# A change to a kernel

A Trainium2 kernel in raw Bass. Each change is traced through the code before it is run; then its result is given, and at the end why.

## The inputs

From the reference program:

~~~python
D_MODEL = 2048
BATCH = 1
SEQ = 256
DEPTH = 2
CHUNK = 64
N_MIXERS = 2
N_FOX = (DEPTH + 1) // 2
N_RWKV = DEPTH // 2
FOX_HEADS = 16
FOX_HEAD_DIM = D_MODEL // FOX_HEADS
Q_BLOCK = 128
RWKV_HEAD_DIM = 64
RWKV_HEADS = D_MODEL // RWKV_HEAD_DIM
DECAY_LORA = 96
AAA_LORA = 96
GATE_LORA = 256
D_FF = 5632
CONV_WIDTH = 3
NORM_EPS = 1e-6
GN_EPS = 64e-5
kernel_name = "hybrid_fox_rwkv7_convffn_adaln"
_drawn_inputs = setup_inputs
def setup_inputs(seed: int = 0) -> dict:
    key = jax.random.key(seed)
    ks = jax.random.split(key, 32)
    D, F, H, N = D_MODEL, D_FF, FOX_HEADS, RWKV_HEAD_DIM
    nrm = lambda k, shape, s: jax.random.normal(k, shape, jnp.float32) * s
    return {
        "x": nrm(ks[0], (BATCH, SEQ, D), 1.0),
        "c": nrm(ks[1], (BATCH, D), 1.0),
        "mod_w": nrm(ks[2], (DEPTH, D, 6 * D), 0.5 * D ** -0.5),
        "mod_b": nrm(ks[3], (DEPTH, 6 * D), 0.01),
        "norm_g": 1.0 + nrm(ks[4], (DEPTH, 4, D), 0.05),
        "fox_w_in": nrm(ks[5], (N_FOX, D, 3 * D + H), D ** -0.5),
        "fox_b_f": jax.random.uniform(ks[6], (N_FOX, H), jnp.float32, 1.0, 5.0),
        "fox_w_out": nrm(ks[7], (N_FOX, D, D), D ** -0.5),
        "rwkv_mu": jax.random.uniform(ks[8], (N_RWKV, 6, D), jnp.float32),
        "rwkv_w0": jax.random.uniform(ks[9], (N_RWKV, D), jnp.float32, -6.0, -1.0),
        "rwkv_w1": nrm(ks[10], (N_RWKV, D, DECAY_LORA), D ** -0.5),
        "rwkv_w2": nrm(ks[11], (N_RWKV, DECAY_LORA, D), 0.1 * DECAY_LORA ** -0.5),
        "rwkv_a0": nrm(ks[12], (N_RWKV, D), 0.1),
        "rwkv_a1": nrm(ks[13], (N_RWKV, D, AAA_LORA), D ** -0.5),
        "rwkv_a2": nrm(ks[14], (N_RWKV, AAA_LORA, D), 0.1 * AAA_LORA ** -0.5),
        "rwkv_g1": nrm(ks[15], (N_RWKV, D, GATE_LORA), D ** -0.5),
        "rwkv_g2": nrm(ks[16], (N_RWKV, GATE_LORA, D), GATE_LORA ** -0.5),
        "rwkv_k_k": 0.85 + nrm(ks[17], (N_RWKV, D), 0.05),
        "rwkv_k_a": 1.0 + nrm(ks[18], (N_RWKV, D), 0.05),
        "rwkv_r_k": nrm(ks[19], (N_RWKV, RWKV_HEADS, N), 0.1),
        "rwkv_w_r": nrm(ks[20], (N_RWKV, D, D), D ** -0.5),
        "rwkv_w_k": nrm(ks[21], (N_RWKV, D, D), D ** -0.5),
        "rwkv_w_v": nrm(ks[22], (N_RWKV, D, D), D ** -0.5),
        "rwkv_w_o": nrm(ks[23], (N_RWKV, D, D), D ** -0.5),
        "rwkv_gn_w": 1.0 + nrm(ks[24], (N_RWKV, D), 0.05),
        "rwkv_gn_b": nrm(ks[25], (N_RWKV, D), 0.01),
        "ffn_w_in": nrm(ks[26], (DEPTH, D, 2 * F), D ** -0.5),
        "ffn_conv_w": nrm(ks[27], (DEPTH, CONV_WIDTH, 2 * F), CONV_WIDTH ** -0.5),
        "ffn_conv_b": nrm(ks[28], (DEPTH, 2 * F), 0.01),
        "ffn_w_out": nrm(ks[29], (DEPTH, F, D), F ** -0.5),
    }
def setup_inputs(seed=0):
    import zlib
    import numpy as np
    out = dict(_drawn_inputs(seed))
    spreads = {}
    factors = {'rwkv_w1': 8.0,
     'rwkv_w2': 8.0,
     'rwkv_a0': 4.289,
     'rwkv_a1': 4.235,
     'rwkv_a2': 4.248,
     'rwkv_gn_w': 4.083,
     'rwkv_gn_b': 8.0,
     'ffn_conv_b': 8.0}
    for name, (base, spread) in spreads.items():
        noise = np.random.default_rng([zlib.crc32(name.encode()), seed]).standard_normal(out[name].shape)
        drawn = base * np.exp(spread * noise) if base else spread * noise
        out[name] = __import__('jax').numpy.asarray(drawn.astype(out[name].dtype))
    for name, factor in factors.items():
        out[name] = (out[name] * factor).astype(out[name].dtype)
    return out
~~~

## The kernel

This version passes the check below. Parts that the changes do not touch are left out, as marked.

~~~python
import math
from contextlib import ExitStack
import numpy as np
import concourse.bass as bass
from concourse import mybir
F32 = mybir.dt.float32
F32R = mybir.dt.float32r
I32 = mybir.dt.int32
ALU = mybir.AluOpType
ACT = mybir.ActivationFunctionType
AX_X = mybir.AxisListType.X
ds = bass.ds
P = 128
D = 2048
S = 256
FF = 5632
KT = D // P
FT = FF // P
TT = S // P
SLAB = 256
# ... lines 21 to 23 left out
HD = 64
CH = S // HD
NR, NH = 4, 4
PIECE_KT = 4
NORM_EPS, GN_EPS = 1e-6, 64e-5
# ... lines 29 to 35 stand in the diff
C_MU = 448
C_CONVW = 544
C_CONVB = C_CONVW + 6 * 2 * FT
C_ALL = C_CONVB + 2 * 2 * FT
MODT = 96
# ... lines 41 to 69 left out
class Phase:
# ... lines 71 to 73 left out
    def __init__(self, iters, pattern, early=0, gemv=0):
# ... lines 75 to 77 left out
        self.iters, self.pattern = iters, pattern
# ... lines 79 to 96 left out
    def raw(self, k):
        ring, n = self.place[k]
        return ring * NR + (self.ring0[ring] + n) % NR
    def landed(self, i, k):
        ring, n = self.place[k]
        return i * (16 * len(self.rings[ring]) // NR) + 16 * ((self.ring0[ring] + n) // NR + 1)
# ... lines 103 to 121 left out
    def inc(self, name):
        n = self.next - len(self.first)
        due = self.first[self.next] if n < 0 else self.names[n % len(self.names)]
        assert due == name, (due, name)
        self.next += 1
        return self.sem, 1
    def at(self, name, i=0):
        if name in self.first:
            return self.sem, self.first.index(name) + 1
        return self.sem, i * len(self.names) + (len(self.first) + self.names.index(name) + 1)
# ... lines 132 to 134 left out
def at_start(i, n):
    return isinstance(i, int) and i == 0 and n <= 0
# ... lines 137 to 143 left out
def trunk(nc, a, out):
    Phase.raw_count = Phase.weight_count = Phase.unit_count = 0
    Phase.ring_count, Phase.holder = [0, 0], {}
    ph_mod = Phase(4, "Mm" * (KT // 2))
    ph_fox = Phase(8, "WW" + spread(10, KT, "M"), early=2)
    ph_fox_out = Phase(2, "WWWW" + spread(12, KT, "M"), early=4)
    ph_up = [None, None]
    ph_down = [None, None]
    ph_up[0] = Phase(UP_GROUPS, "WWWW" + spread(UP_GROUP * 8 - 6, KT, "M") + "WW", early=4)
    ph_up_rest = Phase(UP_ITERS - UP_GROUPS * UP_GROUP, "W" * 8)
# ... lines 154 to 165 stand in the diff
        def sem(name):
            return ctx.enter_context(nc.semaphore(name))
        top = nc.sbuf_usable_end
        base = (nc.sbuf_base + 31) // 32 * 32
        O_X = base
        O_XS = O_X + 4 * KT * S
        O_RAW = O_XS + 8 * KT * S
        O_HI = O_RAW + NR * 4096
        O_LO = O_HI + NH * 4096
        O_ACT = O_LO + NH * 4096
        O_SMALL = O_ACT + 8 * FT * S
        def at(name, offset, shape, dt=F32):
            n = 4
            for s in shape[1:]:
                n *= s
            return nc.alloc_sbuf_tensor_at(name, shape, dt, offset=offset), offset + n
        def take(region, name, shape, dt=F32):
            region[0] = (region[0] + 31) // 32 * 32
            t, region[0] = at(name, region[0], shape, dt)
            assert region[0] <= region[1], (name, region)
            return t
        x, _ = at("x", O_X, [P, KT, S])
        xs, _ = at("xs", O_XS, [P, KT, 2, S], F32R)
        y, _ = at("y", O_XS, [P, KT, S])
        sq, _ = at("sq", O_XS + 4 * KT * S, [P, KT, S])
        raw, _ = at("raw", O_RAW, [P, NR, 1024])
        whi, _ = at("whi", O_HI, [P, NH, 4, SLAB], F32R)
        wlo, _ = at("wlo", O_LO, [P, NH, 4, SLAB], F32R)
        act, _ = at("act", O_ACT, [P, FT, 2, S], F32R)
        small = [O_SMALL, top]
        col = take(small, "col", [P, C_ALL])
        con = take(small, "con", [P, K_MAIN])
        mod = take(small, "mod", [P, 2 * MODT])
        cact = take(small, "cact", [P, KT])
        cexp = take(small, "cexp", [P, KT])
        ncol = take(small, "ncol", [P, KT])
        hka = take(small, "hka", [P, KT])
        hw0 = take(small, "hw0", [P, 2, KT])
        omu = take(small, "omu", [P, 6 * KT])
        pcol = take(small, "pcol", [P, 4, 2])
        gain_in = take(small, "gain_in", [P, KT])
# ... lines 207 to 216 stand in the diff
        fend = small[0]
        ub, e = at("ub", o_macc, [P, 4, S + 2])
        tb4, _ = at("tb4", o_macc, [P, 4, S])
        vb, e = at("vb", (e + 31) // 32 * 32, [P, 4, S])
        small[0] = max(small[0], e)
        r = [O_ACT, O_SMALL]
# ... lines 223 to 225 left out
        r = [O_ACT + 8 * KT * S, O_SMALL]
# ... lines 227 to 242 left out
        sm = take(r, "sm", [P, 2, 3 * P])
        ex = take(r, "ex", [P, 2, 3 * P])
        pt = take(r, "pt", [P, 2, 3 * P])
        nmax = take(r, "nmax", [P, 2, 2])
        den = take(r, "den", [P, 2, 2])
        dinv = take(r, "dinv", [P, 2, 2])
        raw2 = take(r, "raw2", [P, NR, 1024])
        slots = [raw[:, n, :] for n in range(NR)] + [raw2[:, n, :] for n in range(NR)]
        rk, _ = at("rk", O_ACT, [P, KT, 2, S])
        O_V = O_ACT + 8 * KT * S
        O_HB = O_V + 8 * KT * S
        vfm, _ = at("vfm", O_V, [P, KT, S])
        r = [O_HB, O_SMALL]
# ... lines 256 to 263 left out
        xsb, _ = at("xsb", O_V, [P, KT, 2, S], F32R)
# ... lines 265 to 279 left out
        csum = take(r1, "csum", [P, 2 * CH * HD])
# ... lines 281 to 289 left out
        ktok = [take(r3, f"ktok{q}", [P, 2, CH, HD]) for q in range(2)]
        arb = [take(r3, f"arb{q}", [P, 2, CH, HD]) for q in range(2)]
        lw = take(r3, "lw", [P, 4, SLAB])
        yc = take(r3, "yc", U)
        sqy = take(r3, "sqy", U)
        ysb = take(r3, "ysb", U)
        pend = [take(small, f"pend{q}", [P, 2, CH]) for q in range(2)]
        st = take(r1, "st", [P, 2, 2, HD])
        std = take(r1, "std", [P, 2, HD])
        cst = take(r1, "cst", [P, KT, 32])
        nr8 = take(r1, "nr8", [P, 8])
# ... lines 301 to 308 stand in the diff
        ps = [duo[b // 2][:, b % 2, :] for b in range(4)]
        ps += [ctx.enter_context(nc.psum_tensor(f"ps{b}", [P, 512], F32)) for b in range(4, 8)]
        pmod = ps[7]
# ... lines 312 to 314 left out
        raw_in = [sem(f"raw_in{n}") for n in range(2 * NR)]
# ... lines 316 to 320 left out
        gemv_used = sem("gemv_used")
        gemv_out = sem("gemv_out")
        const_in, c_in, rows_in, x_in, fox_in, lvl_in, lw_in, out_done = (
            sem(n) for n in ("const_in", "c_in", "rows_in", "x_in", "fox_in", "lvl_in", "lw_in", "out_done"))
        NROWS = 20
        def steps(name, names, first=""):
            return Steps(sem(name), names, first)
        groups = range(4)
        se_pe = steps("se_pe", "c rows x0 x1 x2 x3 x4 x5 x6 x7")
        se_v = steps("se_v", "csum ce cact cols ncol omu x0 x1 x2 x3 x4 x5 x6 x7")
        se_a = steps("se_a", "cexp")
        norm = [dict(v=steps(f"norm{n}_v", "rinv gain " + (
                         " ".join(f"t{r}" for r in range(8)) if n == 2 else
                         "t0 " + " ".join(f"t{r + 1} lo{r}" for r in range(7)) + " lo7")),
                     a=steps(f"norm{n}_a", "sq0 sq1 sq2 sq3 root " + " ".join(f"hi{r}" for r in range(8))),
                     pe=steps(f"norm{n}_pe", "sum")) for n in range(4)]
        outp = [dict(a=steps(f"out{n}_a", "y sq"), g=steps(f"out{n}_g", "add"),
                     pe=steps(f"out{n}_pe", "sum"), root=steps(f"out{n}_root", "root"),
                     v=steps(f"out{n}_v", "gain rinv t0 t1 x0 t2 x1 t3 x2 x3"))
                for n in range(4)]
        fg_pe = steps("fg_pe", "z")
        fg_a = steps("fg_a", "hi e l")
        fg_v = steps("fg_v", "one lo z abs min ls neg nhi nlo")
        fx_a = steps("fx_a", "q k v")
        at_pe = steps("at_pe", "s t o")
        at_v = steps("at_v", "sel00 sel01 sel10 sel11 sm0 sm1 m00 m01 m10 m11 rd d00 d01 d10 d11 p0 p1 lo0 lo1")
        at_a = steps("at_a", "e00 e01 e10 e11 hi0 hi1")
        up = [dict(a1=steps(f"up{n}_a1", "t0 t1 g"), a2=steps(f"up{n}_a2", "t0 t1 hi"),
                   s1=steps(f"up{n}_s1", "side"), s2=steps(f"up{n}_s2", "side"),
                   u1=steps(f"up{n}_u1", "u"), u2=steps(f"up{n}_u2", "u"),
                   v1=steps(f"up{n}_v1", "p0 p1 c0 c1"), v2=steps(f"up{n}_v2", "p0 p1 c0 c1 prod lo"),
                   z=steps(f"up{n}_z", "zero")) for n in range(2)]
        lo_a = steps("lo_a", "tw ta tg")
        mix_zero = steps("mix_zero", "zero")
        mix_now, mix_sum, mix_hi, mix_lo = (steps(f"mix_{n}", n) for n in ("now", "sum", "hi", "lo"))
        rk_a = [steps(f"rk_a{n}", "s0 s1") for n in range(3)]
        rk_v = [steps(f"rk_v{n}", "s0 s1") for n in range(3)]
        hd_pe = steps("hd_pe", "lora lg n2 nx bon")
        hd_a = steps("hd_a", "sw0 sw1 sa0 sa1 nrm pc pinv gate")
        hd_v = steps("hd_v", "sig cs nmx nr nrc pend kkn r0 r1 kka bneg khat bonv")
        hd_g = steps("hd_g", "c0 c1 c2 c3 k kk0 kk1 sqk t0 t1 kp v rk rk0 rk1 ui")
        pr_pe = steps("pr_pe", "vtok btok ktok pb0 pk0 pb1 pk1 ln "
                      + " ".join(f"z{n}p0 z{n}p1 u{n}p0 u{n}p1" for n in range(1, LEVELS)))
        pr_a = steps("pr_a", "vt bt kt " + " ".join(f"z{n}p{p}" for n in range(1, LEVELS) for p in range(2)))
        pr_v = steps("pr_v", "ub0 arb0 lk0 ub1 arb1 lk1 ln tb "
                     + " ".join(f"u{n}p{p}" for n in range(1, LEVELS) for p in range(2)), "hka nka hw0 one keep cz cst pone")
        sc_pe = steps("sc_pe", " ".join(f"rhs{c} sa{c} m{c} y{c}" for c in range(CH - 1)) + f" rhs{CH - 1} sa{CH - 1} "
# ... lines 368 to 375 left out
        mod_w = [feat(a["mod_w"][n]) for n in range(2)]
# ... lines 377 to 380 left out
        w_down = [feat(a["ffn_w_out"][n]) for n in range(2)]
# ... lines 382 to 404 left out
        def scaled_tile(t):
            return (vb if t // 4 % 2 else tb4)[:, t % 4, :]
        def shift_col(n, t):
# ... lines 408 to 414 stand in the diff
            def grouped(j):
                for s in range(UP_GROUP):
                    body(j * UP_GROUP + s, at_start(j, s), ph_up[0], j, 8 * s)
            if n:
                body(0, True, ph_up[1], 0, 0)
                with engine.Fori(1, UP_ITERS) as i:
                    body(i, False, ph_up[1], i, 0)
                return
# ... lines 423 to 432 stand in the diff
        def chunk_laps(engine, head, lap):
            n = ph_chunk.iters
            head(0, 0)
# ... lines 436 to 442 left out
        def _(sp):
            def piece(ph, i, k, src, n=None):
                slot = ph.raw(k)
                free = ph.freed(i, k)
                if not isinstance(free, int) or free > 0:
                    sp.wait_ge(raw_done, free)
# ... lines 449 to 453 left out
                sp.dma_start(dst, src).then_inc(raw_in[slot], 16)
            def stream(ph, i, wsrc, layer=0, tile0=0):
                w = m = 0
                cols = unit_cols.get(ph, 0)
                for k, c in enumerate(ph.pattern):
# ... lines 459 to 461 left out
                    else:
                        u, kt = divmod(m, KT)
# ... lines 464 to 466 left out
            def laps(n, body):
                body(0)
                with sp.Fori(1, n) as i:
                    body(i)
            sp.dma_start(con[:, :], a["consts"][:, 0:K_MAIN]).then_inc(const_in, 16)
            sp.dma_start(ctok[:, :], rows(a["c"][0])).then_inc(c_in, 16)
# ... lines 473 to 482 left out
            laps(ph_fox.iters, fox_pieces)
            def out_pieces(ph, wt, per_slab, layer=0, tile0=0):
                def one(i):
                    stream(ph, i, lambda w: wt[:, 4 * (w % per_slab):4 * (w % per_slab) + 4,
                                               ds(i * (4 * SLAB) + (w // per_slab) * SLAB, SLAB)], layer, tile0)
                laps(ph.iters, one)
            def up_pieces(n):
                def some(ph, lap0, per):
                    def one(i):
# ... lines 492 to 498 stand in the diff
                some(ph_up[0], 0, UP_GROUP)
# ... lines 500 to 506 stand in the diff
                piece(ph_lora, 0, 2 + k, a1[:, 8 * k:8 * k + 8, :], 8 * LORA)
            for k in range(4):
                piece(ph_lora, 0, 4 + k, g1[:, 4 * k:4 * k + 4, :])
            for j in range(3):
                with sp.Fori(0, 4) as i:
                    stream(ph_rkv[j], i, lambda w: w_rkv[j][:, 4 * (w % 4):4 * (w % 4) + 4,
                                                            ds(i * (2 * SLAB) + (w // 4) * SLAB, SLAB)])
            sp.wait_ge(*norm[2]["a"].at("hi7"))
            sp.dma_start(lvl[:, :, :], a["consts"][:, K_LEVEL:K_LEVEL + LEVELS * P].rearrange(
                "p (l s) -> p l s", l=LEVELS)).then_inc(lvl_in, 16)
            def lora_second(i):
                sp.dma_start(lw[0:LORA, 0, :], a["rwkv_w2"][0][:, ds(i * SLAB, SLAB)]).then_inc(lw_in, 16)
                sp.dma_start(lw[0:LORA, 1, :], a["rwkv_a2"][0][:, ds(i * SLAB, SLAB)]).then_inc(lw_in, 16)
# ... lines 520 to 531 stand in the diff
                sp.wait_ge(*hd_pe.at("lg", i))
                lora_second(i + 1)
                gemv_pieces(i)
            with sp.Fori(2, ph_chunk.iters - 1) as i:
                sp.wait_ge(*hd_pe.at("lg", i))
                lora_second(i + 1)
                gemv_pieces(i)
            gemv_pieces(ph_chunk.iters - 1)
            sp.wait_ge(gemv_used, ph_chunk.iters * KT // 4)
# ... lines 541 to 543 left out
            for n in range(8):
                sp.wait_ge(*fin_a.at(f"x{n}"))
                cols = slice((n // 2) * 4 * P, (n // 2 + 1) * 4 * P)
                sp.dma_start(out[0].rearrange("(t p) d -> p t d", p=P)[:, n % 2, cols],
                             xout[:, n % 2, cols]).then_inc(out_done, 16)
            sp.wait_ge(out_done, 16 * 8)
        @block.gpsimd
        def _(pool):
            def sum_squares(n):
                o = outp[n]
                for s in range(NSLAB - 1):
                    pool.wait_ge(*o["a"].at("sq", s))
                    src = sq[:, 2 * s:2 * s + 2, :].rearrange("p t s -> p (t s)")
                    if s == 0:
                        pool.tensor_copy(sqsum[:, :], src).then_inc(*o["g"].inc("add"))
                    else:
                        pool.wait_ge(*o["g"].at("add", s - 1))
                        pool.tensor_tensor(sqsum[:, :], sqsum[:, :], src, ALU.add).then_inc(*o["g"].inc("add"))
            sum_squares(0)
            sum_squares(1)
            def products(i, q):
# ... lines 565 to 569 left out
                pool.tensor_copy(pcol[:, 0, :], col[:, ds(t0 + C_KK, 2)]).then_inc(*g_.inc("c0"))
                pool.tensor_copy(pcol[:, 1, :], hka[:, ds(t0, 2)]).then_inc(*g_.inc("c1"))
                pool.tensor_copy(pcol[:, 2, :], ncol[:, ds(t0, 2)]).then_inc(*g_.inc("c2"))
                pool.tensor_copy(pcol[:, 3, :], col[:, ds(t0 + C_RK, 2)]).then_inc(*g_.inc("c3"))
# ... lines 574 to 581 left out
                for p in range(2):
                    pool.wait_ge(*hd_a.at(f"sa{p}", i))
                    waited(pool)
                    pool.tensor_scalar(tmpa[:, p, :], sig[:, 1, p, :], pcol[:, 1, p:p + 1], pcol[:, 2, p:p + 1],
                                       ALU.mult, ALU.add).then_inc(*g_.inc(f"t{p}"))
# ... lines 587 to 611 left out
        def _(sc):
            def hi(ph, i, w):
                k = ph.w_at[w]
                slot, half = ph.raw(k), ph.half(w)
# ... lines 616 to 627 left out
            def laps(n, body):
                body(0, True)
                with sc.Fori(1, n) as i:
                    body(i, False)
# ... lines 632 to 647 left out
            def out_proj(n, ph, per_slab, following=None):
# ... lines 649 to 659 left out
                def body(i, first):
                    for s in range(4):
                        for q in range(per_slab):
                            hi_new(ph, i, s * per_slab + q)
                            if s and q == NH - 1:
                                result(i, s - 1)
                    sc.activation(rtab[:, :], eps[0], ACT.Sqrt)
                    result(i, 3)
# ... lines 668 to 756 left out
            def up_proj(n):
                s = up[n]
                def side(i, half):
                    sc.wait_ge(w_used, up_weight(n, i, 4 * half + 3))
                    sc.activation(ub[:, 2 * half:2 * half + 2, 2:S + 2], duo[half][:, :, S:2 * S],
                                  ACT.Copy).then_inc(*s["s2" if half else "s1"].inc("side"))
                def taps(i, half, steps_):
                    sc.wait_ge(*s["u2" if half else "u1"].at("u", i))
                    for m in range(2):
                        c = i * 2 + (half * FT + m)
                        sc.activation(vb[:, 2 * half + m, :], ub[:, 2 * half + m, 2:S + 2], ACT.Identity,
                                      bias=col[:, ds(c + (C_CONVB + 2 * FT * n), 1)],
                                      scale=col[:, ds(c + (C_CONVW + 2 * FT * (3 * n + 2)), 1)]).then_inc(
# ... lines 770 to 773 left out
                def product_hi(i):
                    sc.wait_ge(*s["v2"].at("prod", i))
                    sc.activation(act[:, ds(i * 2, 2), 0, :], vb[:, 2:4, :], ACT.Copy).then_inc(*s["a2"].inc("hi"))
                def body(i, first, ph, j, w0):
                    for w in range(8):
                        hi_new(ph, j, w0 + w)
                        if w == 0 and not first:
                            taps(i - 1, 0, s["a1"])
                        if w == 1 and not first:
                            gelu(i - 1)
                        if w == 3 and not first:
                            side(i - 1, 1)
                        if w == 4 and not first:
                            taps(i - 1, 1, s["a2"])
                        if w == 6 and not first:
                            product_hi(i - 1)
                        if w == 7:
                            if first:
                                sc.wait_ge(*s["z"].at("zero"))
                            side(i, 0)
# ... lines 794 to 813 left out
            def mixed_hi(m, g, buf):
                sc.wait_ge(*mix_sum.at("sum", g + 8 * m))
                sc.activation(mix_to(m)[:, ds(g * 2, 2), 0, :], mx[:, buf, :, :], ACT.Copy).then_inc(*mix_hi.inc("hi"))
            def mix(m):
                if m >= 2:
                    sc.wait_ge(w_used, mix_free(m))
                for g in range(9):
                    if g < 8:
                        if 8 * m + g >= 4:
                            sc.wait_ge(*mix_lo.at("lo", 8 * m + g - 4))
                        mixed_now(m, g, g % 4)
                    if g:
                        mixed_hi(m, g - 1, (g - 1) % 4)
            sc.wait_ge(*norm[2]["a"].at("hi7"))
            for j, (w0_, nw_, func, dst, src) in enumerate((
                    (0, 2, ACT.Tanh, tw[:, :], ps[4][0:LORA, 0:S]),
                    (2, 2, ACT.Copy, ta[:, :], ps[5][0:LORA, 0:S]),
                    (4, 4, ACT.Sigmoid, tg[:, :, :], ps[6][:, :].rearrange("p (m t) -> p m t", m=2)))):
                mix(j)
                for w in range(w0_, w0_ + nw_):
# ... lines 834 to 842 left out
            for j in range(3):
                def side(i, s):
# ... lines 845 to 847 left out
                    sc.activation(dst, duo[s][:, :, S:2 * S], ACT.Copy).then_inc(*rk_a[j].inc(f"s{s}"))
# ... lines 849 to 866 left out
            def sigmoids(i):
                t0 = i * 2
                sc.wait_ge(*hd_pe.at("lora", i))
                for b, nm in enumerate(("sw", "sa")):
                    for p in range(2):
                        sc.activation(sig[:, b, p, :], ps[4 + b][:, p * S:p * S + S], ACT.Tanh,
                                      bias=hw0[:, b, ds(t0 + p, 1)], scale=0.5).then_inc(*hd_a.inc(f"{nm}{p}"))
# ... lines 874 to 876 left out
            def decay_products(i):
# ... lines 878 to 880 left out
                sc.activation(flat(pinv), csum[:, :], ACT.Exp, scale=-DECAY_RATE).then_inc(*hd_a.inc("pinv"))
            def gates(i, q, again):
# ... lines 883 to 885 left out
                sc.activation(flat(gate[q]), ps[6][:, :], ACT.Copy).then_inc(*hd_a.inc("gate"))
# ... lines 887 to 892 left out
            def chunk_lap(i, q, prep=True, turn=True, ahead=True):
                n_ = i - 1
                def out(name, bank):
                    if turn:
                        sc.wait_ge(*sc_pe.at(name, n_))
                        sc.activation((rhs_s if name[0] == "r" else sa)[:, :, :].rearrange("p a s -> p (a s)"),
                                      bank[:, 0:2 * HD], ACT.Copy).then_inc(*sc_a.inc(name))
                def tokens_out(name, dst, b):
                    if prep:
                        sc.wait_ge(*pr_pe.at(f"{name}tok", i))
                        sc.activation(dst[q][:, :, :, :].rearrange("p a c s -> p (a c s)"), ps[b][:, :],
                                      ACT.Copy).then_inc(*pr_a.inc(f"{name}t"))
                def z_out(n):
                    if prep:
                        for p in range(2):
                            sc.wait_ge(*pr_pe.at(f"z{n}p{p}", i))
                            sc.activation(zsb[:, p, :, :].rearrange("p c s -> p (c s)"), ps[p][:, 0:S],
                                          ACT.Copy).then_inc(*pr_a.inc(f"z{n}p{p}"))
# ... lines 911 to 917 stand in the diff
                out("sa0", ps[5])
                tokens_out("k", ktok, 3)
                for c in range(1, CH):
                    out(f"rhs{c}", ps[4])
                    out(f"sa{c}", ps[5])
                if turn:
                    sc.wait_ge(*sc_pe.at(f"y{CH - 1}", n_))
                    sc.activation(flat(ysb), ps[6][:, :], ACT.Copy).then_inc(*sc_a.inc("y"))
# ... lines 926 to 946 left out
                if turn:
                    sc.wait_ge(*sc_v.at("o", n_))
                    sc.activation(act[:, ds(n_ * 2, 2), 0, :], yc[:, :, :], ACT.Copy).then_inc(*sc_a.inc("hi"))
# ... lines 950 to 955 left out
            for n in range(8):
                sc.wait_ge(*fin_pe.at(f"x{n}"))
                sc.activation(xout[:, n % 2, (n // 2) * 4 * P:(n // 2 + 1) * 4 * P], ps[n % 4][:, :],
                              ACT.Copy).then_inc(*fin_a.inc(f"x{n}"))
        @block.vector
        def _(v):
            def lo(ph, i, w):
                k = ph.w_at[w]
                slot, half = ph.raw(k), ph.half(w)
# ... lines 965 to 968 left out
            def adaln(ph, i, m):
                k = ph.m_at[m]
                slot, cols = ph.raw(k), unit_cols[ph]
                u, kt = divmod(m, KT)
                part, full = sums(ph)
                v.wait_ge(raw_in[slot], ph.landed(i, k))
                if kt == 0:
                    if ph is ph_mod:
                        v.wait_ge(*se_v.at("cact"))
# ... lines 978 to 985 left out
                v.scalar_tensor_tensor(full[:, 0:cols] if kt == KT - 1 else part[:, 0:cols], slots[slot][:, 0:cols],
                                       cact[:, kt:kt + 1], part[:, 0:cols], ALU.mult, ALU.add).then_inc(raw_done, 1)
# ... lines 988 to 1010 left out
            def laps(n, body):
                body(0, True)
                with v.Fori(1, n) as i:
                    body(i, False)
# ... lines 1015 to 1019 left out
            def x_norm(n):
# ... lines 1021 to 1023 left out
                v.wait_ge(mod_written, (ph_mod.unit(3), ph_fox.unit(7), ph_down[0].unit(1), ph_rwkv_out.unit(1))[n])
                v.scalar_tensor_tensor(gain_in[:, :], mod[:, scale:scale + KT], 1.0,
                                       col[:, C_NORM + 64 * layer + 32 * which:C_NORM + 64 * layer + 32 * which + KT],
                                       ALU.add, ALU.mult).then_inc(*s["v"].inc("gain"))
# ... lines 1028 to 1047 left out
            def gains(n):
# ... lines 1049 to 1051 left out
                v.wait_ge(mod_written, (ph_fox.unit(7), ph_fox_out.unit(1), ph_chunk.unit(7), ph_down[1].unit(1))[n])
                v.tensor_tensor(gain_out[:, :], mod[:, gt:gt + KT], col[:, g0:g0 + KT], ALU.mult).then_inc(
                    *outp[n]["v"].inc("gain"))
            def residual(n, following):
# ... lines 1056 to 1059 left out
                for g in range(5):
# ... lines 1061 to 1069 left out
                    if g:
                        h = g - 1
                        v.wait_ge(*o["v"].at(f"t{h}"))
                        v.tensor_tensor(x[:, 4 * h:4 * h + 4, :], x[:, 4 * h:4 * h + 4, :], y[:, 4 * h:4 * h + 4, :],
                                        ALU.add).then_inc(*o["v"].inc(f"x{h}"))
                v.wait_ge(*o["v"].at("x3"))
                early(following, 0, 1, 2, 3)
            v.wait_ge(*se_a.at("cexp"))
            v.tensor_scalar(cexp[:, :], cexp[:, :], 1.0, None, ALU.add).then_inc(*se_v.inc("csum"))
            v.wait_ge(*se_v.at("csum"))
            v.reciprocal(cexp[:, :], cexp[:, :]).then_inc(*se_v.inc("ce"))
            v.wait_ge(*se_v.at("ce"))
            v.tensor_tensor(cact[:, :], cexp[:, :], ps[6][:, 0:KT], ALU.mult).then_inc(*se_v.inc("cact"))
            def columns():
                v.wait_ge(*se_pe.at("rows"))
                at_col = 0
                for b, n in enumerate(ROW_COUNTS):
                    last = v.tensor_copy(col[:, at_col:at_col + n], ps[b // 4][:, (b % 4) * P:(b % 4) * P + n])
                    at_col += n
                assert at_col == C_ALL
                last.then_inc(*se_v.inc("cols"))
                v.wait_ge(*se_v.at("cols"))
                v.tensor_scalar(ncol[:, :], col[:, C_KA:C_KA + KT], -1.0, 1.0, ALU.mult, ALU.add).then_inc(
                    *se_v.inc("ncol"))
                v.tensor_scalar(omu[:, :], col[:, C_MU:C_MU + 6 * KT], -1.0, 1.0, ALU.mult, ALU.add).then_inc(
                    *se_v.inc("omu"))
            def x_in_tiles(g):
                v.wait_ge(*se_pe.at(f"x{g}"))
                v.tensor_copy(x[:, 2 * g:2 * g + 2, :], ps[4 + g % 3][:, :].rearrange("p (m t) -> p m t", m=2)).then_inc(
                    *se_v.inc(f"x{g}"))
            def mod_body(i, first):
                for m in range(KT):
                    if first and m == KT // 2 - 1:
# ... lines 1103 to 1105 left out
                    adaln(ph_mod, i, m)
                adaln_out(ph_mod, i)
# ... lines 1108 to 1112 left out
            v.tensor_copy(oner[:, :], ones[0:HEADS, :]).then_inc(*fg_v.inc("one"))
            v.wait_ge(*fg_a.at("hi"))
            v.tensor_tensor(wfl[:, :, :], wf[:, :, :], wfh[:, :, :].bitcast(F32), ALU.subtract).then_inc(*fg_v.inc("lo"))
            def gate_first():
                v.wait_ge(*fg_pe.at("z"))
                v.tensor_scalar(gz[:, :], ps[3][0:HEADS, 0:S], bf[:, 0:1], None, ALU.add).then_inc(*fg_v.inc("z"))
# ... lines 1119 to 1121 left out
            def gate_second():
# ... lines 1123 to 1127 left out
                v.tensor_tensor_scan(negc[:, :], con[0:HEADS, K_ONE:K_ONE + 1].broadcast_to([HEADS, S]), ga[:, :], 0.0,
                                     ALU.mult, ALU.add).then_inc(*fg_v.inc("neg"))
# ... lines 1130 to 1139 left out
            def softmax_max(a_):
                v.wait_ge(*at_pe.at("s", a_))
                for h in range(2):
                    v.tensor_tensor(sm[:, h, :], ps[3 + h][:, 0:3 * P], causal[:, :], ALU.add).then_inc(
# ... lines 1144 to 1188 left out
            def out_proj(n, ph, following=None):
                def body(i, first):
                    per_slab = ph.nw // 4
                    hooks = {3 * per_slab + 6: lambda: adaln_out(ph, i, 0)} if ph.units == 2 else None
                    pieces(ph, i, hooks)
                    if ph.units:
                        adaln_out(ph, i, ph.units - 1)
# ... lines 1196 to 1203 left out
            def up_proj(n):
                s = up[n]
                v.memset(ub[:, :, 0:2], 0.0).then_inc(*s["z"].inc("zero"))
                def joined(i, half):
                    v.wait_ge(*s["s2" if half else "s1"].at("side", i))
                    u = ub[:, 2 * half:2 * half + 2, 2:S + 2]
                    v.tensor_tensor(u, duo[half][:, :, 0:S], u, ALU.add).then_inc(*s["u2" if half else "u1"].inc("u"))
                def conv(i, half, a_, st_):
                    v.wait_ge(*a_.at("t1", i))
                    for tap, nm in ((1, "p"), (0, "c")):
                        for m in range(2):
# ... lines 1215 to 1218 left out
                            v.scalar_tensor_tensor(vb[:, q, :], ub[:, q, tap:tap + S], col[:, ds(c, 1)], vb[:, q, :],
                                                   ALU.mult, ALU.add).then_inc(*st_.inc(f"{nm}{m}"))
# ... lines 1221 to 1230 left out
                def body(i, first, ph, j, w0):
                    hooks = {7: lambda: joined(i, 0)}
                    if not first:
                        hooks |= {1: lambda: conv(i - 1, 0, s["a1"], s["v1"]), 3: lambda: joined(i - 1, 1),
                                  5: lambda: second_half(i - 1), 6: lambda: product_lo(i - 1)}
                    if ph is ph_up[0] and n == 0 and w0 == 0 and not first:
                        hooks[4] = lambda: adaln_out(ph_up[0], j - 1)
                    if ph is ph_up_rest and at_start(j, 0):
                        hooks[4] = lambda: adaln_out(ph_up[0], UP_GROUPS - 1)
                    pieces(ph, j, hooks, w0, 8)
                up_laps(v, n, body)
                conv(UP_ITERS - 1, 0, s["a1"], s["v1"])
                joined(UP_ITERS - 1, 1)
                early(ph_down[n], 0)
                second_half(UP_ITERS - 1)
                early(ph_down[n], 1)
                product_lo(UP_ITERS - 1)
                early(ph_down[n], 2, 3)
                v.wait_ge(*s["v2"].at("lo", UP_ITERS - 1))
            x_root(1)
            x_norm(1)
            up_proj(0)
            out_proj(1, ph_down[0], ph_lora)
            x_root(2)
            x_norm(2)
            v.memset(hb[:, :, 0:1], 0.0).then_inc(*mix_zero.inc("zero"))
            v.wait_ge(*mix_zero.at("zero"))
            def mixed_sum(m, g, buf):
                v.wait_ge(*mix_now.at("now", g + 8 * m))
                for t in range(2):
                    last = v.scalar_tensor_tensor(
                        mx[:, buf, t, :], hb[:, ds(g * 2 + t, 1), 0:S].rearrange("p a s -> p (a s)"),
                        col[:, ds(g * 2 + (C_MU + KT * MIXES[m] + t), 1)], mx[:, buf, t, :], ALU.mult, ALU.add)
# ... lines 1264 to 1279 left out
            for j in range(3):
                def result(i, s):
# ... lines 1282 to 1284 left out
                    v.tensor_tensor(dst, duo[s][:, :, 0:S], dst, ALU.add).then_inc(*rk_v[j].inc(f"s{s}"))
# ... lines 1286 to 1299 left out
            v.tensor_scalar(hka[:, :], col[:, C_KA:C_KA + KT], 0.5, None, ALU.mult).then_inc(*pr_v.inc("hka"))
            v.wait_ge(*pr_v.at("hka"))
            v.tensor_tensor(ncol[:, :], ncol[:, :], hka[:, :], ALU.add).then_inc(*pr_v.inc("nka"))
            v.tensor_scalar(hw0[:, :, :], col[:, C_W0:C_W0 + 2 * KT].rearrange("p (b t) -> p b t", b=2), 0.5, None,
                            ALU.mult).then_inc(*pr_v.inc("hw0"))
            v.memset(keep[:, :], 1.0).then_inc(*pr_v.inc("one"))
            v.wait_ge(*pr_v.at("one"))
            v.memset(keep[:, :].rearrange("p (c s) -> p c s", s=HD)[:, :, 0:1], 0.0).then_inc(*pr_v.inc("keep"))
            v.memset(cst[:, :, :], 0.0).then_inc(*pr_v.inc("cz"))
            v.wait_ge(*pr_v.at("cz"))
            v.tensor_copy(cst[:, :, 0], cact[:, :]).then_inc(*pr_v.inc("cst"))
            v.memset(pcum[:, :, :, 0:1], 1.0).then_inc(*pr_v.inc("pone"))
            v.nop().then_inc(*sc_v.inc("first"))
            def decays(i, q):
# ... lines 1314 to 1317 left out
                v.tensor_scalar(sig[:, 0, :, :], sig[:, 0, :, :], 0.5, 0.5, ALU.mult, ALU.add).then_inc(*c_.inc("sig"))
                v.wait_ge(*c_.at("sig", i))
                v.tensor_tensor_scan(csum[:, :], keep[:, :], sig[:, 0, :, :].rearrange("p a s -> p (a s)"), 0.0,
                                     ALU.mult, ALU.add).then_inc(*c_.inc("cs"))
# ... lines 1322 to 1332 left out
                v.tensor_copy(pend[q][:, :, :], pcum[:, :, :, HD]).then_inc(*c_.inc("pend"))
# ... lines 1334 to 1496 left out
        def _(pe):
            def slab(ph, i, w0_, n, bank, src, tokens=False, ready=None, only=None):
                for q in range(n) if only is None else only:
# ... lines 1500 to 1502 left out
                    for k in range(PIECE_KT):
                        if ready and k % 2 == 0 and ready(2 * q + k // 2):
                            pe.wait_ge(*ready(2 * q + k // 2))
                        kt = PIECE_KT * q + k
                        begin, end = q == 0 and k == 0, q == n - 1 and k == PIECE_KT - 1
                        for m in range(2):
                            for h, (w_, s_) in enumerate(((whi, 0), (whi, 1), (wlo, 0))):
# ... lines 1510 to 1513 left out
                                last = pe.matmul(ps[bank][:, m * S:m * S + S], lhs, rhs,
                                                 start=begin and m == 0 and h == 0, stop=end and h == 2,
                                                 skip_group_check=True)
                    last.then_inc(w_used, 1)
            def paired_slab(ph, i, w0_, bank, src, ready=None):
                for q in range(4):
# ... lines 1520 to 1522 left out
                    for k in range(PIECE_KT):
                        if ready and k % 2 == 0 and ready(2 * q + k // 2):
                            pe.wait_ge(*ready(2 * q + k // 2))
                        kt = PIECE_KT * q + k
                        for m in range(2):
                            pe.matmul(ps[bank + m][:, :], whi[:, half, k, m * P:m * P + P],
                                      src[:, kt, :, :].rearrange("p u s -> p (u s)"), start=kt == 0, stop=False,
                                      skip_group_check=True)
# ... lines 1531 to 1533 left out
            def adaln_sum(ph, i, u=0):
# ... lines 1535 to 1542 left out
                for t in range(n):
                    last = pe.matmul(pmod[:, t:t + 1], full[:, t * P:t * P + P], ones[:, 0:1], start=True, stop=True,
                                     skip_group_check=True)
# ... lines 1546 to 1553 left out
            def out_proj(n, ph, per_slab, ready, started=False):
                o = outp[n]
                def body(i):
                    for s in range(4):
                        if s == 0 and started and at_start(i, 0):
                            continue
                        slab(ph, i, s * per_slab, per_slab, s, act,
                             ready=(lambda r_: ready if r_ == 2 * per_slab - 2 else None) if s == 0 else None)
                        if ph.units == 2 and s == 2:
                            adaln_sum(ph, i, 0)
                    if ph.units:
                        adaln_sum(ph, i, ph.units - 1)
# ... lines 1566 to 1597 left out
            def scores(a_):
# ... lines 1599 to 1601 left out
                for h in range(2):
                    for t in range(2):
                        dst = ps[3 + h][:, 0:P] if t == 0 else ps[3 + h][:, P:3 * P]
                        n = P * (t + 1)
                        pe.matmul(dst, qf[:, h, t * P:t * P + P], kf[:, h, 0:n], start=True, stop=False,
                                  skip_group_check=True)
                        for u in range(2):
                            last = pe.matmul(dst, oner[:, :], nsel[:, h, u, 0:n], start=False, stop=u == 1,
                                             skip_group_check=True)
# ... lines 1611 to 1617 left out
            def values(a_):
                pe.wait_ge(*at_v.at("p1", a_))
                pe.wait_ge(*fx_a.at("v", a_))
                for h in range(2):
                    pe.matmul(ps[3 + h][:, 0:S], vt_fox[:, 0, h * P:h * P + P], pt[:, h, 0:S], start=True, stop=False,
                              skip_group_check=True)
# ... lines 1624 to 1658 left out
            def up_proj(n):
                def body(i, first, ph, j, w0):
                    paired_slab(ph, j, w0, 0, xs, ready=(lambda r_: norm[2 * n + 1]["v"].at(f"lo{r_}")) if first else None)
                    paired_slab(ph, j, w0 + 4, 2, xs)
                    if n == 0 and ph is ph_up[0] and w0 == 8 * (UP_GROUP - 1):
                        adaln_sum(ph, j)
# ... lines 1665 to 1668 left out
            for j, (w0_, nw_) in enumerate(((0, 2), (2, 2))):
                for q in range(nw_):
# ... lines 1671 to 1673 left out
                    for k in range(8):
                        kt = 8 * q + k
# ... lines 1676 to 1716 left out
                        last = small_mm(bank[:, p * S + t * P:p * S + t * P + P],
                                        src[:, 4 * p + 2 * t:4 * p + 2 * t + 2, :].rearrange("p a s -> p (a s)"), ident)
                last.then_inc(*name)
# ... lines 1720 to 1735 stand in the diff
                pe.wait_ge(*hd_g.at("sqk", i))
                compact(ps[5], 0, sqk, hd_pe.inc("n2"))
            def kk_spread(i):
# ... lines 1739 to 1752 left out
            def chunk_lap(i, q, prep=True, turn=True, ahead=True):
# ... lines 1754 to 1787 left out
                def solve(c):
# ... lines 1789 to 1795 left out
                    last_.then_inc(*sc_pe.inc(f"sa{c}"))
                def state_y(c):
                    if not turn:
                        return
                    pe.wait_ge(*sc_a.at(f"sa{c}", n_))
# ... lines 1801 to 1958 left out
~~~

## The check

Each version is built for the chip and then run in the instruction-level simulator with its race detector on. The run must end, and the outputs must be finite and agree with the reference within bounds. A version can fail by a data race, a semaphore race, a deadlock, NaN or inf, wrong values, a read of memory that it has not written, or a refusal by the build. The simulator fills memory that was never written with NaN and refuses most reads of bytes that still belong to an earlier tile.

## Change 1, to the kernel above

~~~diff
--- before.py
+++ after.py
@@ -29,7 +29,7 @@
 DECAY_RATE = -math.exp(-0.5)
 UP_ITERS = FF // SLAB
 DOWN_PIECES = FT // PIECE_KT
-UP_GROUP, UP_GROUPS = 3, 4
+UP_GROUP, UP_GROUPS = 3, 7
 C_COND, C_W0, C_A0, C_KK, C_KA, C_RK, C_GNW, C_GNB = range(0, 128, 16)
 C_NORM = 128
 C_MODB = 256
@@ -154,12 +154,12 @@
     ph_down[0] = Phase(2, "WWWW" + spread(4 * DOWN_PIECES - 4, KT), early=4)
     ph_lora = Phase(1, "W" * 8, early=4)
     ph_rkv = [Phase(4, "W" * 8) for _ in range(3)]
-    ph_chunk = Phase(8, "m" * (KT // 2), gemv=1)
+    ph_chunk = Phase(8, "m" * (KT // 4), gemv=1)
     ph_rwkv_out = Phase(2, "WWWW" + spread(12, KT, "M"))
     ph_up[1] = Phase(UP_ITERS, "W" * 8, early=4)
     ph_down[1] = Phase(2, "WWWW" + spread(4 * DOWN_PIECES - 4, KT), early=4)
-    unit_cols = {ph_mod: 1024, ph_fox: 768, ph_fox_out: 1024, ph_up[0]: 512, ph_down[0]: 1024, ph_chunk: 512, ph_rwkv_out: 1024, ph_down[1]: 1024}
-    unit_tile0 = {ph_mod: 0, ph_fox: 32, ph_fox_out: 80, ph_up[0]: MODT, ph_down[0]: MODT + 16, ph_chunk: MODT + 32, ph_rwkv_out: MODT + 64,
+    unit_cols = {ph_mod: 1024, ph_fox: 768, ph_fox_out: 1024, ph_up[0]: 640, ph_down[0]: 1024, ph_chunk: 256, ph_rwkv_out: 1024, ph_down[1]: 1024}
+    unit_tile0 = {ph_mod: 0, ph_fox: 32, ph_fox_out: 80, ph_up[0]: MODT, ph_down[0]: MODT + 32, ph_chunk: MODT + 48, ph_rwkv_out: MODT + 64,
                   ph_down[1]: MODT + 80}
     ctx = ExitStack()
     with ctx:
@@ -207,10 +207,12 @@
         gain_out = take(small, "gain_out", [P, KT])
         rs = take(small, "rs", [P, S])
         rtab = take(small, "rtab", [P, 1])
-        sqsum = take(small, "sqsum", [P, 2 * S])
+        o_sum_up = small[0] = (small[0] + 31) // 32 * 32
+        macc_up = take(small, "macc_up", [P, 640])
+        sqsum, _ = at("sqsum", o_sum_up, [P, 2 * S])
         o_macc = small[0] = (small[0] + 31) // 32 * 32
         o_mfin_up = small[0] = (small[0] + 31) // 32 * 32
-        mfin_up = take(small, "mfin_up", [P, 512])
+        mfin_up = take(small, "mfin_up", [P, 640])
         o_macc = small[0]
         macc = take(small, "macc", [P, 1024])
         mfin = take(small, "mfin", [P, 1024])
@@ -301,8 +303,10 @@
         sd8 = take(r1, "sd8", [P, 8])
         nrb, _ = at("nrb", o_mfin_up, [P, 8, HD])
         sdb = take(r3, "sdb", [P, 8, HD])
-        rhs_s = take(small, "rhs_s", [P, 2, HD])
-        sa = take(small, "sa", [P, 2, HD])
+        rhs_s, e = at("rhs_s", o_sum_up + 8 * S, [P, 2, HD])
+        assert e <= o_sum_up + 4 * 640
+        sa, e = at("sa", o_mfin_up + 4 * 8 * HD, [P, 2, HD])
+        assert e <= o_mfin_up + 4 * 640
         r = [O_ACT, O_SMALL]
         xout = take(r, "xout", [P, TT, D])
         duo = [ctx.enter_context(nc.psum_tensor(f"ps{b}{b + 1}", [P, 2, 512], F32)) for b in (0, 2)]
@@ -408,7 +412,7 @@
             k = MODT * (n // 2) + 3 * KT * (n % 2) + t
             return mod[:, k:k + 1]
         def sums(ph):
-            return (sqsum, mfin_up) if ph is ph_up[0] else (macc, mfin)
+            return (macc_up, mfin_up) if ph is ph_up[0] else (macc, mfin)
         def up_weight(n, i, w):
             return i * 8 + (ph_up[n].w0 + w + 1)
         def up_laps(engine, n, body):
@@ -423,10 +427,7 @@
             grouped(0)
             with engine.Fori(1, UP_GROUPS) as j:
                 grouped(j)
-            past = UP_GROUPS * UP_GROUP
-            body(past, False, ph_up_rest, 0, 0)
-            with engine.Fori(1, UP_ITERS - past) as i:
-                body(i + past, False, ph_up_rest, i, 0)
+            body(UP_GROUPS * UP_GROUP, False, ph_up_rest, 0, 0)
         def waited(engine):
             engine.nop(nofuse=True)
         heads = (slice(0, HD), slice(HD, P))
@@ -492,7 +493,10 @@
                         stream(ph, i, lambda w: w_up[n][:, 4 * (w % 4):4 * (w % 4) + 4,
                                                         ds(i * (per * SLAB) + ((lap0 + w // 8) * SLAB + (w // 4 % 2) * FF),
                                                            SLAB)], 1, 0)
-                    laps(ph.iters, one)
+                    if ph.iters == 1:
+                        one(0)
+                    else:
+                        laps(ph.iters, one)
                 if n:
                     some(ph_up[1], 0, 1)
                     return
@@ -500,7 +504,7 @@
                 some(ph_up_rest, UP_GROUPS * UP_GROUP, 1)
             out_pieces(ph_fox_out, fox_w_out, 4, 0, 80)
             up_pieces(0)
-            out_pieces(ph_down[0], w_down[0], DOWN_PIECES, 1, 16)
+            out_pieces(ph_down[0], w_down[0], DOWN_PIECES, 1, 32)
             for k in range(2):
                 piece(ph_lora, 0, k, w1[:, 8 * k:8 * k + 8, :], 8 * LORA)
             for k in range(2):
@@ -520,12 +524,12 @@
                 sp.dma_start(lw[:, 2:4, :], a["rwkv_g2"][0].rearrange("(k p) n -> p k n", p=P)[
                     :, :, ds(i * SLAB, SLAB)]).then_inc(lw_in, 16)
             def gemv_pieces(i):
-                for k in range(KT // 2):
+                for k in range(KT // 4):
                     slot = ph_chunk.raw(k)
-                    if not at_start(i, k - NR + 1):
-                        sp.wait_ge(gemv_used, i * (KT // 4) + ((k - NR) // 2 + 1))
-                    sp.dma_start(slots[slot].rearrange("p (k n) -> p k n", k=2),
-                                 mod_w[1][:, 2 * k:2 * k + 2, ds(i * 512 + 32 * P, 512)]).then_inc(raw_in[slot], 16)
+                    if not at_start(i, 0):
+                        sp.wait_ge(gemv_used, i * (KT // 4) + (k - NR + 1))
+                    sp.dma_start(slots[slot].rearrange("p (k n) -> p k n", k=4),
+                                 mod_w[1][:, 4 * k:4 * k + 4, ds(i * 256 + 48 * P, 256)]).then_inc(raw_in[slot], 16)
             sp.wait_ge(w_used, ph_rkv[2].weight(3, 7))
             lora_second(0)
             for i in range(2):
@@ -911,7 +915,7 @@
                 def gemv_result():
                     if prep:
                         sc.wait_ge(gemv_used, i * (KT // 4) + KT // 4)
-                        sc.activation(mfin[:, 0:512], ps[7][:, :], ACT.Copy).then_inc(gemv_out, 1)
+                        sc.activation(mfin[:, 0:256], ps[7][:, 0:256], ACT.Copy).then_inc(gemv_out, 1)
                 tokens_out("v", vtok, 1)
                 out("rhs0", ps[4])
                 tokens_out("b", btok, 2)
@@ -1720,16 +1724,12 @@
             def gemv(i, b):
                 if b == 0 and not at_start(i, ph_chunk.unit0):
                     pe.wait_ge(mod_written, ph_chunk.unit(i, -1))
-                for k in (2 * b, 2 * b + 1):
-                    pe.wait_ge(raw_in[ph_chunk.raw(k)], ph_chunk.landed(i, k))
+                pe.wait_ge(raw_in[ph_chunk.raw(b)], ph_chunk.landed(i, b))
                 waited(pe)
-                for k in (2 * b, 2 * b + 1):
-                    for e in range(2):
-                        kt = 2 * k + e
-                        g = kt % 4
-                        last = pe.matmul(ps[7][32 * g:32 * g + 32, :], cst[:, kt, :],
-                                         slots[ph_chunk.raw(k)][:, 512 * e:512 * e + 512], start=b == 0, stop=b == 3,
-                                         skip_group_check=True, tile_position=(0, 32 * g))
+                for g in range(4):
+                    last = pe.matmul(ps[7][32 * g:32 * g + 32, 0:256], cst[:, 4 * b + g, :],
+                                     slots[ph_chunk.raw(b)][:, 256 * g:256 * g + 256], start=b == 0, stop=b == 3,
+                                     skip_group_check=True, tile_position=(0, 32 * g))
                 last.then_inc(gemv_used, 1)
             def kk_norms(i):
                 pe.wait_ge(*hd_a.at("sa1", i))
~~~

### Trace

1. The diff in order.
   - `UP_GROUPS` goes from 4 to 7.
   - `ph_chunk` carries 4 "m" pieces a lap instead of 8.
   - Columns per unit: `ph_up[0]` 512 to 640, `ph_chunk` 512 to 256. First tiles: `ph_down[0]` MODT+32, `ph_chunk` MODT+48.
   - `macc_up` of 640 columns is new and `sqsum` aliases it. `mfin_up` grows to 640.
   - `rhs_s` and `sa` move onto the tails of these two.
   - `sums` returns `macc_up`.
   - `up_laps` and `up_pieces` handle a one-lap rest.
   - The `ph_down[0]` source tile becomes 32.
   - `gemv_pieces`, `gemv_result` and `gemv` are reshaped, on `raw_in`, `gemv_used` and ps[7].

2. Up-projection laps. `UP_ITERS` is 5632/256 = 22. Seven groups of 3 cover bodies 0..20, and `body(UP_GROUPS * UP_GROUP, ...)` is body 21. The rest phase has 22-21 = 1 lap of 8 W. The Fori trips cover j = 1..6: j=1 runs bodies 3..5, j=6 runs 18..20. The tail `conv(UP_ITERS - 1, ...)` uses 21, which matches. `up_weight` is `i*8 + w0 + w + 1`; body 21 uses weights 168..175 past w0, contiguous with 7*24 = 168. On SP, the rest takes `one(0)` with lap0 = 21, giving columns 21*256 = 5376..5631, plus FF for the second half. That is in bounds.

3. Does the last adaLN unit of `ph_up[0]` still get written out? PE sums at `w0 == 8 * (UP_GROUP - 1)` in every group, 7 sums. Vector writes unit j-1 at hook 4 of group j for j = 1..6, and unit 6 through `ph is ph_up_rest and at_start(j, 0)`, where j is the Python 0. That makes seven of each.

4. Tile coverage in layer 1. `ph_up[0]` gives 7 units of 5 tiles, 35 tiles: 0..34. `ph_down[0]` gives 2 of 8: 32..47. `ph_chunk` gives 8 of 2: 48..63. `ph_rwkv_out` covers 64..79 and `ph_down[1]` 80..95. All 96 are covered, but tiles 32, 33 and 34 are written twice. Would the second write differ? Both come from the same `mod_w[1]` columns: the up stream passes (1, 0), and the down stream now passes (1, 32) against MODT+32. Each is the same dot product with `cact`, so the values agree. Unit 6 reads source columns 3840..4479, inside 12288.

5. Could the double write race? Both are writes by Vector's `adaln_out`: unit 6 in body 21, the other a whole projection lap later, behind a PE sum that itself follows later Vector accumulation. The readers of 32..47 are `gains(2)`, which waits for `ph_chunk.unit(7)`, after both. `x_norm(2)` reads tiles 16..31 and its shift is 0..15. It waits for `ph_down[0].unit(1)`, later than unit 6. `x_norm(3)` uses 48..79 after `ph_rwkv_out.unit(1)`, later than the chunk units. All tiles are ready.

6. Buffers in bytes. `macc_up` is 2560. `sqsum` takes the first 2048, and `rhs_s` starts at 8*256 = 2048 and takes 2*64*4 = 512, ending at 2560. `nrb` takes 8*64*4 = 2048 of `mfin_up`; `sa` covers 2048..2560. Neither touches its neighbour in the chunk phase. Earlier owners are the `ph_up[0]` accumulator and the PE sum of its unit 6. ACT writes `rhs_s` and `sa` only in chunk laps, after `sc_pe` waits behind down, lora and rkv work; `mod_written` for unit 6 precedes `x_norm(2)`, which feeds the lora and rkv work. `sum_squares(n)` later touches only the 2048 bytes of `sqsum`. Vector's first `macc_up` writes follow out 0, whose sum feeds norm 1.

7. Space. The fixed growth is 512 + 512, and the two removed takes are 512 + 512, so the sum is unchanged at the end of `small`. `ub`/`vb` move up by 1024 and end before the later takes, which shrank by as much. `fend` also moves by 1024; whatever is bounded by it stands in left-out lines.

8. Reshaped GEMV data. SP writes `mod_w[1][:, 4k:4k+4, ...256]` as four runs of 256 floats, a 1024-float slot. PE block b reads slot `raw(b)` at 256*g with `cst[:, 4*b+g, :]`, so kt = 4b+g. For b=0 it is kt 0..3, for b=3 it is 12..15, each once. Source columns `i*256 + 48*P`: lap 0 starts at tile 48, lap 7 at tile 62, agreeing with MODT+48.

9. PSUM. Output goes to 32-partition quadrants g = 0..3 of ps[7], columns 0:256. `start` is at b=0 once per quadrant, so no second start clears an open group; the Trainium skill's PSUM page puts the clear at bank × written quadrants. The `cst` columns other than 0 are zero, so each quadrant writes 32 rows, and ACT reads `ps[7][:, 0:256]`, all written. `adaln_sum` then needs two tiles; its `n` is in left-out lines, like Vector's width in `adaln_out`, both serving phases of differing `unit_cols`.

10. Slot reuse. Four pieces per lap fill one ring of NR = 4, so piece k keeps its slot each lap. Lap 0 issues with no wait. At lap 1, k=0 waits for `4 + (0-3)` = 1, the increment of gemv(0, 0); k=3 waits for 4, gemv(0, 3). In lap 4: 13..16. In lap 7: 25..28. Each is exactly the last reader of that slot. `landed` grows by 16*4/4 = 16 a lap, one DMA a slot, and PE waits for the full count before reading. The next DMA on that slot follows the matmul after that wait, so no two DMAs share the count in flight.

11. Totals and cycles. gemv increments four times a lap: `gemv_result` waits for 4i+4, and the end waits for 8*16//4 = 32, which is reached. Could SP block itself? It waits for `lg` of i, issues `lora_second(i + 1)`, then waits only for gemv of lap i-1, whose pieces it issued before. Nothing in lap i's pieces needs lap i's own consumption any longer. The ps[7] reuse stays behind the `mod_written` wait at b == 0, and `waited(pe)` still follows the landing wait.

12. Ring parity. `ph_up[0]` has 24+16 = 40 pieces a lap and the rest has 8, both multiples of 4. M pieces of 640 columns fit a 1024-column slot; pmod uses 5 columns.

13. No fault emerges. The riskiest new access is the write of piece k over its slot after one lap, closed by `sp.wait_ge(gemv_used, i * (KT // 4) + (k - NR + 1))`. The double-written tiles 32..34 carry equal values. The residual doubt lies in the left-out `Phase` body and the space after `fend`. The forecast is a pass.

Verdict before the run: it passes the check (chance of passing: 83 in 100).

### Result

The version failed with a data race.

~~~text
RaceCondition: Single-core race (core 0)
WRITE(act_56) without proper synchronization with prior op WRITE(raw2_104) that updates raw_in4 to 1136, but this WRITE only waited on raw_in4 >= 1120. The prior op is SDMA packets on HWDGE queue of SP (qSPDynamicHW) engines 0,1,2,3,4,5,6,7,8,9,10,11,12,13,14,15 (#577 on engine 0).
Prior Instruction I-1031 :  SP DMACopy out=[dt.float32@raw2_104_set:[[4096, 128], [1, 640]], R64[SP_bcreg0_lo:SP_bcreg0_hi]] in=[dt.float32@in_mod_w_set:R[SP_tmp_1029][[12288, 128], [1, 640]], R64[SP_bcreg0_lo:SP_bcreg0_hi]] queue=qSPDynamicHW mode=Copy oob_is_err=True cce_op=AluOpType.bypass single_packet=False ant_dge_precooked=True  update:S[raw_in4]+=16
Current Instruction I-3360 : ACT Activation out=[dt.float32r@act_56_set:R[Activation_tmp_3358][[22528, 128], [512, 2], [1, 256]]] in=[dt.float32@vb_78_set+512:[[1024, 128], [1, 512]], 0, 1, 0] func=ActivationFunctionType.Copy  update:S[up0_a2]++1
~~~

## Trying a fix

The message sets `product_hi`'s ACT write into `act` against an SP load of 640 columns into `raw2`. `raw_in4` guards slot 4, the first of `raw2`; ACT is known to be behind 1120, but the load reaches 1136.

Both tensors lie in `O_ACT`..`O_SMALL`. Recounted with M on `raw2` and m on `raw`, slot 4 gets 8 + 32 + 8 = 48 loads before `ph_up[0]`. The count 1136 is load 71, the 23rd there: lap 5, bodies 15..17. By then `act` is written from 14*4096 = 57344 bytes on. Four groups stopped M loads after body 11. `UP_GROUPS` = 7 set this off.

The M pieces need slots outside `act`. `ph_down` and `ph_chunk` likely use `raw` already, so mark `ph_up[0]` with "m". `ph_rwkv_out` keeps M: its `act` ends at 32768 bytes, below `raw2`.

~~~diff
--- before.py
+++ after.py
@@ -150,5 +150,5 @@
     ph_up = [None, None]
     ph_down = [None, None]
-    ph_up[0] = Phase(UP_GROUPS, "WWWW" + spread(UP_GROUP * 8 - 6, KT, "M") + "WW", early=4)
+    ph_up[0] = Phase(UP_GROUPS, "WWWW" + spread(UP_GROUP * 8 - 6, KT, "m") + "WW", early=4)
     ph_up_rest = Phase(UP_ITERS - UP_GROUPS * UP_GROUP, "W" * 8)
     ph_down[0] = Phase(2, "WWWW" + spread(4 * DOWN_PIECES - 4, KT), early=4)
~~~

No load of the up projection touches `raw2` any longer, so `act` may fill over it. Ring 0 carries 24 + 16 = 40 pieces a lap, a multiple of `NR`, and 640 columns fit a slot. The new risk is a wait cycle, since weights and adaLN pieces now share four slots; a weight four pieces on still needs only an earlier weight consumed. The left-out `Phase` and a fault hidden behind this race remain in doubt. Chance of passing: 85 in 100.

The patched version passed the check.

The run bears out the overlap and the route of "m" to `raw`, which the try inferred, since the choice of ring stands in left-out lines; the patched version was not run on a chip. It cures the fault and keeps seven groups. Given up is the separate ring: adaLN pieces now share four slots with weights. The forecast's "needs only an earlier weight consumed" is wrong: `adaln` increments `raw_done` too, so adaLN pieces count.

## Why change 1 failed

A streaming slot's own bytes may not be written through another tensor while the slot is in use, unless waits order the two: the code places `raw2` inside `act`, and the message reports the pair. Before the change the streaming ended first. No place that `take` allows helps seven groups, since `raw2` must begin at tile 36 or lower.

The results could also be wrong on a chip (not run there). The Trainium skill's DMA page makes the full completion count the sign that data has landed; activations or modulation weights may be overwritten.

The trace in hindsight. Step 12 went wrong: "both multiples of 4. M pieces of 640 columns fit a 1024-column slot". It checked count and width but never asked which memory the second ring's slots occupy. Step 6 tested only the new small tensors for shared bytes, and step 2 established streaming through body 20 without setting it beside the `act` writes.

The printed lines sufficed to raise the question. `slots` appends `raw2[:, n, :]`, `take` bounds `raw2` by `O_SMALL`, and `product_hi` writes `act[:, ds(i * 2, 2), 0, :]`. The start of `raw2` is not printed, but it is at tile 36 or lower, and bodies 18 to 20 write tiles 34 to 39. Before the change, streaming ended at body 11, where the highest tile written was 21; that version passed.

Step 13 ranked the `gemv` slot reuse as the riskiest access and laid the doubt on left-out lines; the lengthened streaming was riskier. The double-written modulation tiles of step 4 are not what the message reports.

To carry over. When a loop keeps a streaming ring in use for more trips, find the bytes under every slot and compare them with what each added trip writes to any tensor aliased there, using every start the allocator permits if the exact one is unknown.
